# A change to a kernel

A Trainium2 kernel in Tile. Each change is traced through the code before it is run; then its result is given, and at the end why.

## The inputs

From the reference program:

~~~python
D_MODEL = 1024
BATCH = 1
SEQ = 1024
DEPTH = 1
DEC_BATCH = 8
DEC_SEQ = 1
PAST_LEN = 8192
PAGE_SIZE = 128
N_HEADS = 8
HEAD_DIM_K = 128
HEAD_DIM_V = 128
QK_DIM = N_HEADS * HEAD_DIM_K
V_DIM = N_HEADS * HEAD_DIM_V
QKV_DIM = 2 * QK_DIM + V_DIM
SHORT_CONV = 4
CHUNK = 64
CONF_DIM = D_MODEL // 2
CONF_CONV = 31
D_FF = 2816
FFN_CONV = 3
IN_COLS = QKV_DIM + V_DIM + 2 * N_HEADS + 2 * CONF_DIM + 2 * D_MODEL
NORM_EPS = 1e-6
kernel_name = "hybrid_gated_deltanet_conformer_convffn_step"
_first_inputs = setup_inputs
_narrow_inputs = setup_inputs
~~~

The reference program's inputs, by name, type and shape:

~~~text
x_prompt: float32 [1, 1024, 1024]
x_sample: float32 [8, 1, 1024]
state_delta: float32 [1, 8, 8, 128, 128]
state_qkv_conv: float32 [1, 8, 3, 3072]
state_conf_conv: float32 [1, 8, 30, 512]
state_ffn_conv: float32 [1, 8, 2, 5632]
norm_mix_w: float32 [1, 1024]
w_in: float32 [1, 1024, 7184]
conv_qkv_w: float32 [1, 4, 3072]
a_log: float32 [1, 8]
dt_bias: float32 [1, 8]
delta_norm_w: float32 [1, 128]
w_o_delta: float32 [1, 1024, 1024]
conf_conv_w: float32 [1, 31, 512]
conf_conv_b: float32 [1, 512]
conf_ln_w: float32 [1, 512]
conf_ln_b: float32 [1, 512]
w_o_conf: float32 [1, 512, 1024]
w_out: float32 [1, 1024, 1024]
norm_ffn_w: float32 [1, 1024]
w_up: float32 [1, 1024, 5632]
ffn_conv_w: float32 [1, 3, 5632]
ffn_conv_b: float32 [1, 5632]
w_down: float32 [1, 2816, 1024]
norm_final_w: float32 [1024]
~~~

## The kernel

This version passes the check below. Parts that the changes do not touch are left out, as marked.

~~~python
from contextlib import ExitStack
import numpy as np
import concourse.bass as bass
import concourse.tile as tile
from concourse import mybir
F32 = mybir.dt.float32
F32R = mybir.dt.float32r
I32 = mybir.dt.int32
AF = mybir.ActivationFunctionType
ALU = mybir.AluOpType
PSUM = bass.MemoryType.PSUM
DRAM = bass.MemoryType.DRAM
P = 128
D = 1024
KT = D // P
T = 1024
NB = 8
NT = T + NB
TH = 344
NTH = 3
NH = 8
NC = T // P
HB = 32
CONF = 512
CI = CONF // P
CW = 31
SC = 4
FF = 2816
NF = FF // P
FW = 3
EPS = 1e-6
Q = NT // 4
HB2 = 2 * Q
KH = KT // 2
FH = NF // 2
MAGIC = 1597463007.0
ZP = 3
QS = float(P) ** -0.5
C_ID = 0
C_TRI = 128
C_X0 = 256
C_MEAN = C_X0 + 256
C_N = C_MEAN + 128
C_MID = C_N
C_SUF = C_MID + 128
C_ALL = C_SUF + 128
IN_SHAPES = dict(
# ... lines 48 to 54 left out
OUT_SHAPES = dict(
# ... lines 56 to 58 left out
def body(tc, I, O):
    nc = tc.nc
    top = ExitStack()
    R = dict(reuse_waits="tile")
    def mul(out, a, b):
        nc.vector.tensor_tensor(out=out, in0=a, in1=b, op=ALU.mult)
    def add(out, a, b):
        nc.vector.tensor_tensor(out=out, in0=a, in1=b, op=ALU.add)
    def sub(out, a, b):
        nc.vector.tensor_tensor(out=out, in0=a, in1=b, op=ALU.subtract)
    def stt(out, a, s, b, op0, op1):
        nc.vector.scalar_tensor_tensor(out=out, in0=a, scalar=s, in1=b, op0=op0, op1=op1)
    def split(hi, lo, x):
        nc.scalar.copy(hi, x)
        sub(lo, x, hi.bitcast(F32))
    with top:
        top.enter_context(tc.manual_schedule(engines={mybir.EngineType.PE}))
        dram = top.enter_context(tc.tile_pool(name="dram", bufs=1, space=DRAM))
        cp = top.enter_context(tc.tile_pool(name="const", bufs=1, side="left", **R))
        wst, ast, mst = ExitStack(), ExitStack(), ExitStack()
        wp = wst.enter_context(tc.tile_pool(name="wp", bufs=2, side="left", **R))
        ap = ast.enter_context(tc.tile_pool(name="act", bufs=1, side="left", **R))
        mmp = mst.enter_context(tc.tile_pool(name="mmp", bufs=2, space=PSUM, **R))
        const = cp.tile([P, C_N], F32, name="const")
        ident = const[:, C_ID:C_ID + P]
        ones = cp.tile([P, P], F32, name="ones")
# ... lines 85 to 88 left out
        nrm = cp.tile([P, 3, KT], F32, name="nrm")
        th = [(t * TH, TH, TH if t < 2 else T - 2 * TH) for t in range(NTH)]
        def rsqrt(out, x, pool, shape, iters=3):
            t = pool.tile(shape, F32, tag="rs_t", name="rs_t")
            nc.vector.tensor_scalar(out=out.bitcast(I32), in0=x.bitcast(I32), scalar1=-0.5, scalar2=MAGIC,
                                    op0=ALU.mult, op1=ALU.add)
            for _ in range(iters):
                mul(t, out, out)
                stt(t, t, -0.5, x, ALU.mult, ALU.mult)
                stt(out, t, 1.5, out, ALU.add, ALU.mult)
# ... lines 99 to 114 left out
        def load_w(src, pool, htag="whi", ltag="wlo", bufs=3):
            kt = src.shape[1]
            hi = pool.tile([P, kt, P], F32R, tag=htag, name="whi", bufs=bufs)
            lo = pool.tile([P, kt, P], F32R, tag=ltag, name="wlo", bufs=bufs)
            return split_w(src, hi, lo)
        def split_w(src, hi, lo):
            kt = src.shape[1]
            for k in range(0, kt, 4):
                raw = wp.tile([P, 4, P], F32, tag="wraw", name="wraw")
                nc.sync.dma_start(raw, src[:, k:k + 4, :])
                nc.scalar.copy(hi[:, k:k + 4], raw)
                weng["e"].tensor_tensor(out=lo[:, k:k + 4], in0=raw, in1=hi[:, k:k + 4].bitcast(F32), op=ALU.subtract)
            return hi, lo
        def next_w():
            while wstate["i"] < wstate["n"] and len(wstate["ready"]) < 3:
                wstate["ready"].append(load_w(wlist[wstate["i"]], wp))
                wstate["i"] += 1
            return wstate["ready"].pop(0)
        bg = []
        def tick():
            for job in list(bg):
                if job["wait"] > 1:
                    job["wait"] -= 1
                    continue
                try:
                    job["wait"] = int(2 * (next(job["gen"]) or 1))
                except StopIteration:
                    job["done"] = True
                    bg.remove(job)
        def spawn(gen, wait=1):
            job = dict(gen=gen, wait=wait, done=False)
            bg.append(job)
            return job
        def finish(job):
            while not job["done"]:
                tick()
# ... lines 151 to 164 left out
        def mmtile():
            return mmp.tile([P, TH], F32, tag="mm", name="mm")
        cst = ExitStack()
        cf = cst.enter_context(tc.tile_pool(name="conf", bufs=1, side="left", **R))
        hhi = [ap.tile([P, KT, TH], F32R, tag=f"ahi{t}", name=f"hhi{t}") for t in range(NTH)]
        hlo = [ap.tile([P, KT, TH], F32R, tag=f"alo{t}", name=f"hlo{t}") for t in range(NTH)]
        def hrhs(t):
            return (lambda k: hhi[t][:, k, :]), (lambda k: hlo[t][:, k, :])
        def col_rsqrt_g(pool, ps1, ps2, acc, w, scale, wait=4, urgent=False):
# ... lines 174 to 176 left out
            r = pool.tile([P, nj], F32, tag="nrm_r", name="nrm_r", bufs=2)
            x = pool.tile([P, nj], F32, tag="nrm_x", name="nrm_x", bufs=2)
# ... lines 179 to 195 left out
        cqw = cp.tile([P, NH, 3, SC], F32, name="cqw")
        ccw = cp.tile([P, CI, CW], F32, name="ccw")
        ccv = cp.tile([P, 3, CI], F32, name="ccv")
        dnw = cp.tile([P, 1], F32, name="dnw")
        bab = cp.tile([16, 1], F32, name="bab")
        alog = cp.tile([P, NH], F32, name="alog")
        d_gc = dram.tile([2, NH * NC, P], F32, name="d_gc")
        d_dec = dram.tile([2, NB, NH], F32, name="d_dec")
        d_og = dram.tile([NH, P, T], F32, name="d_og")
        d_c = dram.tile([CI, P, T], F32, name="d_c")
        d_ga = dram.tile([KT, P, NT], F32, name="d_ga")
        d_gb = dram.tile([KT, P, NT], F32, name="d_gb")
        d_ch = dram.tile([CI, P, NT], F32, name="d_ch")
        d_vn = dram.tile([NH, NB, P], F32, name="d_vn")
        d_x1 = dram.tile([KT, P, NT], F32, name="d_x1")
        d_y = dram.tile([NF, P, NT], F32, name="d_y")
        hs = ExitStack()
        dp = hs.enter_context(tc.tile_pool(name="dp", bufs=1, side="right", **R))
        zdec = dp.tile([P, NH, NB], F32, name="zdec")
        cdec = dp.tile([P, CI, NB], F32, name="cdec")
        bdec = dp.tile([P, NB, NH], F32, name="bdec")
        adec = dp.tile([P, NB, NH], F32, name="adec")
        od = dp.tile([P, NH, NB], F32, name="od")
        ogd = dp.tile([P, NH, NB], F32, name="ogd")
        sgp = hs.enter_context(tc.tile_pool(name="sgp", bufs=4, side="right", **R))
# ... lines 221 to 223 left out
        hp = hstk.enter_context(tc.tile_pool(name="hp", bufs=1, side="right", **R))
        pst = hs.enter_context(tc.tile_pool(name="pst", bufs=3, space=PSUM, **R))
        psc = hs.enter_context(tc.tile_pool(name="psc", bufs=1, space=PSUM, **R))
        qpo = hp.tile([P, 24, SC - 1], F32, name="qpo")
        cpo = cf.tile([P, CI, CW - 1], F32, name="cpo")
        tt = hp.tile([P, NC, P], F32, name="tt")
        nc.gpsimd.memset(tt, 0.0)
        def trp():
            return pst.tile([P, 512], F32, tag="tr", name="tr")
        def load_x(t, between={}):
            t0 = t * TH
            slots = ((hp, "vs", 1), (hp, "am", 2), (hp, "vb", 1), (hp, "oo", 1)), \
                ((hp, "vT", 1), (hp, "ab", 1), (hp, "gr", 1), (hp, "Sb", 1)), \
                ((hp, "zT", 1), (hp, "am", 2), (hp, "pt", 2), (hp, "kt", 1))
            xs_ = [p.tile([P, 2, TH], F32, tag=g, name="xt", bufs=b) for p, g, b in slots[t]]
            for k in range(0, KT, 2):
                nc.sync.dma_start(xs_[k // 2], I["xT"][k:k + 2, :, t0:t0 + TH].rearrange("k p t -> p k t"))
                if k in between:
                    between[k]()
            return [xs_[k // 2][:, k % 2, :] for k in range(KT)]
        def apply1(t, xk, rb, pk=()):
            for k in range(KT):
                stt(xk[k], xk[k], nrm[:, 0, k:k + 1], rb, ALU.mult, ALU.mult)
                nc.scalar.copy(hhi[t][:, k, :], xk[k])
            for k in range(KT):
                ins = (nc.gpsimd if k in pk else nc.vector).tensor_tensor(
                    out=hlo[t][:, k, :], in0=xk[k], in1=hhi[t][:, k, :].bitcast(F32), op=ALU.subtract)
            return ins
        last = {}
        def norm1(t, xk, acc, wait):
            if wait:
                yield wait
            rb = yield from col_rsqrt_g(hp, trp, trp, acc, TH, 1.0 / D, 4, True)
            last[t] = apply1(t, xk, rb, () if t == 1 else (2, 4, 6))
        w0, w1, w2 = [[wp.tile([P, KT, P], F32R, tag=g, name=g, bufs=3) for g in ("whi", "wlo")] for _ in range(3)]
        raw0 = [wp.tile([P, 4, P], F32, tag="wraw", name="wraw") for _ in range(2)]
        raw1 = cf.tile([P, KT, P], F32, tag="cacc", name="raw1")
        raw2 = hp.tile([P, KT, P], F32, tag="kT", name="raw2", bufs=2)
        acc1, acc2 = [hp.tile([P, 2, TH], F32, tag="kT", name="accs", bufs=2)[:, i, :] for i in range(2)]
        acc0 = hp.tile([P, TH], F32, tag="xs", name="acc0")
        sqt = [hp.tile([P, TH], F32, tag="raw", name="sq", bufs=2) for _ in range(2)]
        qs = [hp.tile([P, 2, TH], F32, tag="qT", name="sq", bufs=2) for _ in range(2)]
        sqt += [qs[0][:, 0, :], qs[0][:, 1, :], qs[1][:, 0, :]]
        acc1b = qs[1][:, 1, :]
        def raw_load(i):
            return lambda: nc.sync.dma_start(raw0[i], wlist[0][:, 4 * i:4 * i + 4, :])
        def sq_add(acc, x, first, eng=nc.gpsimd):
            if first:
                nc.scalar.activation(acc, x, AF.Square)
                return
            sq = sqt.pop(0)
            sqt.append(sq)
            nc.scalar.activation(sq, x, AF.Square)
            eng.tensor_tensor(out=acc, in0=acc, in1=sq, op=ALU.add)
        def split_h(w, raw, i):
            split(w[0][:, 4 * i:4 * i + 4], w[1][:, 4 * i:4 * i + 4], raw)
        with tc.manual_schedule(engines={mybir.EngineType.DVE, mybir.EngineType.Activation}):
            dmy = hp.tile([P, 1], F32, tag="fx", name="dmy")
# ... lines 282 to 311 left out
        NG = NH * NC
        bcol = hp.tile([P, NH, NC], F32, name="bcol")
        gcc = hp.tile([P, NH, NC], F32, name="gcc")
        gam = hp.tile([P, NH, NC], F32, name="gam")
        eg = hp.tile([P, NH, NC], F32, name="eg")
        gl = hp.tile([P, NH, NC], F32, name="gl")
        def tiles3(todo):
            for t in range(NTH):
                for w, ev in todo:
                    ps = mmtile()
                    gemm(ps, w, hrhs(t), KT)
                    ev(t, ps, *th[t])
        def first_tiles(evs):
            rb0 = hp.tile([P, TH], F32, tag="zs", name="rb0")
            ws = []
            nj = {}
            def norm0():
                rb = yield from col_rsqrt_g(hp, trp, trp, acc0, TH, 1.0 / D, 4, True)
                nc.scalar.copy(rb0, rb)
            def renorm0():
                yield 6
                with tc.issue_after(last[2].ins):
                    apply1(0, x0, rb0, (2, 4, 6))
# ... lines 335 to 374 left out
        def beta_alpha(bas):
            scr = hp.tile([P, T], F32, tag="vs", name="scr")
            used = dict(n=0)
            cum = hp.tile([P, 2, P], F32, tag="kt", name="cum")
            nc.sync.dma_start(cum.rearrange("p a b -> p (a b)"), I["const"][:, C_N:C_ALL])
            mid, suf = cum[:, 0], cum[:, 1]
            def carve(*sh):
                n = int(np.prod(sh))
                o, used["n"] = used["n"], used["n"] + n
                v = scr[:, o:o + n]
                return v.rearrange("p (c e) -> p c e", e=sh[-1]) if len(sh) > 1 else v
# ... lines 386 to 443 left out
        def qkv_tile(h, j, dst, sq):
            w = cqw[:, h, j, :]
            raws = []
            def ev(t, ps, t0, n, npr):
                raw = hp.tile([P, SC - 1 + TH], F32, tag="raw", name="raw", bufs=2)
# ... lines 449 to 463 left out
        def z_tile(h, dst):
            def ev(t, ps, t0, n, npr):
                nc.scalar.activation(dst[:, t0:t0 + npr], ps[:, 0:npr], AF.Silu)
                if t == 2:
                    nc.scalar.activation(zdec[:, h, :], ps[:, npr:n], AF.Silu)
            tiles3([(next_w(), ev)])
        def glu_tiles(i):
            u = cf.tile([P, CW - 1 + T], F32, tag="u", name="u")
            stc = cf.tile([P, NB, CW], F32, tag="stc", name="stc")
# ... lines 473 to 475 left out
            def ev_b(t, ps, t0, n, npr, rb=None):
                sbs[t] = cf.tile([P, TH], F32, tag="sb", name="sb")
                if rb is not None:
                    mul(sbs[t], ps, rb)
                    ps = sbs[t]
                nc.scalar.activation(sbs[t], ps, AF.Tanh, scale=0.5)
                if rb is None:
                    nc.gpsimd.tensor_scalar(out=sbs[t], in0=sbs[t], scalar1=0.5, scalar2=0.5, op0=ALU.mult, op1=ALU.add)
            def ev_a(t, ps, t0, n, npr, rb=None):
                if rb is not None:
                    stt(sbs[t], sbs[t], 1.0, rb, ALU.add, ALU.mult)
                    stt(u[:, CW - 1 + t0:CW - 1 + t0 + npr], ps[:, 0:npr], 0.5, sbs[t][:, 0:npr], ALU.mult, ALU.mult)
                    return
                mul(u[:, CW - 1 + t0:CW - 1 + t0 + npr], ps[:, 0:npr], sbs[t][:, 0:npr])
                if t == 2:
                    mul(stc[:, :, CW - 1], ps[:, npr:n], sbs[t][:, npr:n])
# ... lines 492 to 497 left out
        def conf_conv(i, u, stc):
            nc.sync.dma_start(O["cs"][i], stc)
            acc = cf.tile([P, T], F32, tag="cacc", name="cacc")
# ... lines 501 to 511 left out
        CP = NT // 4
        def conf_norm():
            for q in range(4):
                t0 = q * CP
                c = cf.tile([P, CI, CP], F32, tag="u", name="c")
                scr = cf.tile([P, 3, CP], F32, tag="cacc", name="cscr")
# ... lines 518 to 540 left out
        def gate_ev(dst):
            def ev(t, ps, t0, n, npr):
                sg = sgp.tile([P, TH], F32, tag="sg", name="sg")
                nc.scalar.activation(sg, ps, AF.Tanh, scale=0.5)
                nc.scalar.dma_start(dst[:, t0:t0 + n], sg)
            return ev
        def gate(dst):
            tiles3([(next_w(), gate_ev(dst))])
        cs = [slice(c * P, (c + 1) * P) for c in range(NC)]
        def flip(src):
            ty = hp.tile([P, T], F32, tag="ty", name="ty")
            d_t = dram.tile([P, T], F32, tag="d_t", name="d_t", bufs=2)
            nc.vector.transpose(out=ty, in_=src.rearrange("p (c b r) -> p b c r", b=4, r=HB))
            nc.gpsimd.dma_start(d_t, ty)
            tv = hp.tile([P, T], F32, tag="ty", name="tv")
            dv = d_t.rearrange("(a r) (b x) -> b r a x", r=HB, b=4)
            for b in range(4):
                nc.gpsimd.dma_start(tv[HB * b:HB * (b + 1)].rearrange("p (a x) -> p a x", a=4), dv[b])
            return tv.rearrange("p (a c s) -> p c a s", a=4, c=NC)
        def turn(src):
            for half in range(2):
                g = trp()
                gv = g.rearrange("p (c i) -> p c i", i=P)
                for i in range(4):
                    nc.tensor.transpose(gv[:, i, :], src[:, cs[half * 4 + i]], ident)
                yield half, gv
        def sumsq(src, ss, h):
            if h in (0, NH - 1):
                for half, gv in turn(src):
                    for i in range(4):
                        c = half * 4 + i
                        jk = hp.tile([P, P], F32, tag="jk", name="jk")
# ... lines 573 to 577 left out
            for c in range(NC):
                jk = hp.tile([P, P], F32, tag="jk", name="jk")
                nc.scalar.activation(jk.rearrange("p (a s) -> p a s", a=4), tv[:, c], AF.Square,
                                     accum_out=ss[:, c:c + 1])
        def delta_a(X):
# ... lines 583 to 587 left out
            d_a = dram.tile([4, NC, HB, HB], F32, tag="d_a", name="d_a", bufs=2)
            d_x = dram.tile([HB, 4, NC, HB], F32, tag="d_x", name="d_x", bufs=2)
            gr = hp.tile([P, NC, P], F32, tag="gr", name="gr")
# ... lines 591 to 593 left out
            am = hp.tile([P, NC, P], F32, tag="am", name="am", bufs=2)
            for c in range(NC):
                nc.scalar.activation(am[:, c, :], gr[:, c, :], AF.Abs, bias=gcc[:, h, c:c + 1], scale=-1.0)
            yield 1
            nc.scalar.activation(am.rearrange("p c i -> p (c i)"), am.rearrange("p c i -> p (c i)"), AF.Exp, scale=-1.0)
            pt = hp.tile([P, NC, P], F32, tag="pt", name="pt", bufs=2)
            yield 1
            mul(pt, am, tri.unsqueeze(1).to_broadcast([P, NC, P]))
            X.update(gr=gr, am=am, pt=pt)
            yield 4
            ss = hp.tile([P, NC], F32, tag="ss", name="ss")
            for half in range(2):
                g = trp()
                gv = g.rearrange("p (c i) -> p c i", i=P)
                for i in range(4):
                    c = half * 4 + i
                    nc.tensor.matmul(gv[:, i, :], kT[:, cs[c]], kT[:, cs[c]], start=True, stop=True)
                for i in range(4):
                    c = half * 4 + i
                    jk = hp.tile([P, P], F32, tag="jk", name="jk")
                    nc.vector.scalar_tensor_tensor(out=jk, in0=gv[:, i, :], scalar=1.0, in1=ident, op0=ALU.mult,
                                                   op1=ALU.mult, accum_out=ss[:, c:c + 1])
                mul(am[:, 4 * half:4 * half + 4, :], gv, am[:, 4 * half:4 * half + 4, :])
                yield
            rk = hp.tile([P, NC], F32, tag="rk", name="rk")
            sc = hp.tile([P, 4, NC], F32, tag="sc", name="sc", bufs=2)
# ... lines 620 to 627 left out
            for c in range(NC):
                nc.scalar.activation(am[:, c, :], am[:, c, :], AF.Copy, scale=c1[:, c:c + 1])
            yield 2
            for b in range(4):
                nc.sync.dma_start(d_a[b].rearrange("c i j -> i c j"),
                                  am[HB * b:HB * (b + 1), :, HB * b:HB * (b + 1)])
            ab = hp.tile([P, HB, HB], F32, tag="ab", name="ab")
            for g in range(4):
                nc.sync.dma_start(ab[HB * g:HB * (g + 1)].rearrange("p i j -> p (i j)"),
                                  d_a.rearrange("b c i j -> (b c) (i j)"))
            xx = hp.tile([P, HB, 8], F32, tag="xx", name="xx")
            nc.gpsimd.tensor_copy(xx.rearrange("p i s -> p (i s)"), X0c)
            yield 4
            tmp = hp.tile([P, HB, 8], F32, tag="xt", name="xt")
# ... lines 642 to 648 left out
            xr = hp.tile([P, 8, HB], F32, tag="xt", name="xr")
# ... lines 650 to 652 left out
            dt = hp.tile([P, NC, HB], F32, tag="dt", name="dt")
# ... lines 654 to 658 left out
        def delta_q(X):
# ... lines 660 to 664 left out
            gr2 = hp.tile([P, NC, P], F32, tag="gr", name="gr2")
# ... lines 666 to 668 left out
            for half in range(2):
                g = trp()
                gv = g.rearrange("p (c i) -> p c i", i=P)
                for i in range(4):
                    c = half * 4 + i
                    nc.tensor.matmul(gv[:, i, :], kT[:, cs[c]], qT[:, cs[c]], start=True, stop=True)
                mul(pt[:, 4 * half:4 * half + 4, :], gv, pt[:, 4 * half:4 * half + 4, :])
                yield
            ss = hp.tile([P, NC], F32, tag="ss", name="ss")
# ... lines 678 to 681 left out
        def delta_b(X):
            h, kT, qT, vT = X["h"], X["kT"], X["qT"], X["vT"]
            while "qdone" not in X:
                yield
            am, pt = X["am"], X["pt"]
            brk, c1, nc1g, rqs = X["sc"]
            kt = hp.tile([P, NC, P], F32, tag="kt", name="kt")
            vs = hp.tile([P, NC, P], F32, tag="vs", name="vs")
            for src, dst, scl in ((vT, vs, brk), (kT, kt, eg[:, h, :])):
                if h in (0, NH - 1):
                    for half, gv in turn(src):
                        for i in range(4):
                            c = half * 4 + i
                            nc.scalar.activation(dst[:, c, :], gv[:, i, :], AF.Copy, scale=scl[:, c:c + 1])
                        yield
                    X["vt"] = True
# ... lines 698 to 700 left out
                for c in range(NC):
                    nc.scalar.activation(dst[:, c, :].rearrange("p (a s) -> p a s", a=4), tv[:, c], AF.Copy,
                                         scale=scl[:, c:c + 1])
                X["vt"] = True
            while "dt" not in X:
                yield
            dt, d_x = X["dt"], X["d_x"]
            for b in range(4):
                blk = slice(HB * b, HB * (b + 1))
                nc.vector.tensor_copy(tt[blk, :, blk], dt[blk])
            zp = trp()
            zv = zp[:, 0:256].rearrange("p (c i) -> p c i", i=HB)
            zs = hp.tile([P, NC, HB], F32, tag="zs", name="zs")
            xs = hp.tile([P, NC, HB], F32, tag="xs", name="xs")
            ev, odd = (slice(0, 32), slice(64, 96)), (slice(32, 64), slice(96, 128))
            nc.vector.transpose(out=xs.rearrange("p c i -> p (c i)"), in_=dt.rearrange("p c i -> p (c i)"))
            for c in range(NC):
                for e, o in zip(ev, odd):
                    nc.tensor.matmul(zv[e, c, :], am[o, c, e], dt[o, c, :], start=True, stop=True)
            with tc.high_priority():
                for e in ev:
                    nc.scalar.activation(zs[e], zv[e], AF.Copy, scale=-1.0)
            yield 2
            tp_ = trp()
            tv = tp_[:, 0:256].rearrange("p (c i) -> p c i", i=HB)
            for c in range(NC):
                for e in ev:
                    nc.tensor.matmul(tv[e, c, :], xs[e, c, :], zs[e, c, :], start=True, stop=True)
            with tc.high_priority():
                for e, o in zip(ev, odd):
                    nc.scalar.copy(tt[e, :, o], tv[e])
            yield 2
            t1p = trp()
            t1v = t1p.rearrange("p (c i) -> p c i", i=64)
            z2p = trp()
            z2v = z2p.rearrange("p (c i) -> p c i", i=64)
            for c in range(NC):
                nc.tensor.transpose(t1v[0:64, c, :], tt[0:64, c, 0:64], ident[0:64, 0:64])
            for c in range(NC):
                nc.tensor.matmul(z2v[0:64, c, :], am[64:128, c, 0:64], tt[64:128, c, 64:128], start=True, stop=True)
            t1 = hp.tile([64, NC, 64], F32, tag="zs", name="t1")
            z2 = hp.tile([64, NC, 64], F32, tag="xs", name="z2")
            with tc.high_priority():
                nc.scalar.copy(t1, t1v[0:64])
                nc.scalar.activation(z2, z2v[0:64], AF.Copy, scale=-1.0)
            yield 2
            t2p = trp()
            t2v = t2p.rearrange("p (c i) -> p c i", i=64)
            for c in range(NC):
                nc.tensor.matmul(t2v[0:64, c, :], t1[:, c, :], z2[:, c, :], start=True, stop=True)
            with tc.high_priority():
                nc.scalar.copy(tt[0:64, :, 64:128], t2v[0:64])
# ... lines 753 to 756 left out
            S = None
            oo = hp.tile([P, NC, P], F32, tag="oo", name="oo")
            ms = hp.tile([P, NC], F32, tag="ms", name="ms", bufs=2)
            for c in range(NC):
                if c > 0:
                    pk = psc.tile([P, P], F32, tag="ch", name="pk")
                    nc.tensor.matmul(pk, kT[:, cs[c]], S, start=True, stop=True)
                    with tc.high_priority():
                        stt(vs[:, c, :], pk, nc1g[:, c:c + 1], vs[:, c, :], ALU.mult, ALU.add)
                    yield 1.5
                pv = psc.tile([P, P], F32, tag="ch", name="pv")
                nc.tensor.matmul(pv, tt[:, c, :], vs[:, c, :], start=True, stop=True)
                vn = hp.tile([P, P], F32, tag="vn", name="vn", bufs=2)
                with tc.high_priority():
                    nc.scalar.copy(vn, pv)
                po = psc.tile([P, P], F32, tag="o", name="po")
                if c > 0:
                    nc.tensor.matmul(po, qT[:, cs[c]], S, start=True, stop=False)
                yield 1
                psS = psc.tile([P, P], F32, tag="S", name="psS")
                nc.tensor.matmul(psS, kt[:, c, :], vn, start=True, stop=True)
                Sn = hp.tile([P, P], F32, tag="S", name="S", bufs=2)
                with tc.high_priority():
                    if c > 0:
                        stt(Sn, S, gl[:, h, c:c + 1], psS, ALU.mult, ALU.add)
                    else:
                        nc.vector.tensor_copy(Sn, psS)
                nc.tensor.matmul(po, pt[:, c, :], vn, start=c == 0, stop=True)
                S = Sn
                nc.scalar.activation(oo[:, c, :], po, AF.Square, accum_out=ms[:, c:c + 1])
                nc.scalar.copy(oo[:, c, :], po)
                yield 1.5 if c else 2
            nc.sync.dma_start(O["dp"][:, h, :], S)
            X.update(oo=oo, ms=ms, chained=True)
            X["fin"] = spawn(delta_c(X))
        def delta_c(X):
# ... lines 793 to 795 left out
            f = hp.tile([P, NC], F32, tag="f", name="f", bufs=2)
            x = hp.tile([P, NC], F32, tag="fx", name="fx")
# ... lines 798 to 803 left out
            for c in range(NC):
                nc.scalar.activation(oo[:, c, :], oo[:, c, :], AF.Copy, scale=f[:, c:c + 1])
            yield 2
            if 0 < h < NH - 1:
# ... lines 808 to 818 left out
            for qr in range(4):
                g = trp()[:, 0:256]
                gv = g.rearrange("p (c i) -> p c i", i=P)
                for i in range(2):
                    c = qr * 2 + i
                    nc.tensor.transpose(gv[:, i, :], oo[:, c, :], ident)
                og = oo[:, 2 * qr:2 * qr + 2, :].rearrange("p c i -> p (c i)")
                sl = slice(256 * qr, 256 * qr + 256)
                stt(og, g, dnw, zT[:, sl], ALU.mult, ALU.mult)
                if h == NH - 1:
# ... lines 829 to 833 left out
        def decode(h, sq_):
            nc.sync.dma_start(O["qs"][h], sq_)
            Sb = hp.tile([P, NB, P], F32, tag="Sb", name="Sb")
            nc.sync.dma_start(Sb, I["sdel"][h])
            qd = hp.tile([P, 3, NB], F32, tag="qd", name="qd")
            pr = hp.tile([P, 3, NB, SC], F32, tag="prd", name="prd")
# ... lines 840 to 843 left out
            kq = hp.tile([P, 2, NB], F32, tag="kq", name="kq")
            s2 = hp.tile([P, 2, NB], F32, tag="s2", name="s2")
            r = hp.tile([P, 16], F32, tag="rd", name="rd")
            nc.scalar.activation(s2, qd[:, 0:2, :], AF.Square)
            yield 8
            ps = trp()
            nc.tensor.matmul(ps[:, 0:16], ones, s2.rearrange("p a b -> p (a b)"), start=True, stop=True)
            x = hp.tile([P, 16], F32, tag="xd", name="xd")
            nc.vector.tensor_scalar(out=x, in0=ps[:, 0:16], scalar1=EPS, scalar2=None, op0=ALU.add)
# ... lines 853 to 855 left out
            dk = hp.tile([P, NB], F32, tag="dk", name="dk")
            mul(dk, kq[:, 0], kq[:, 1])
            yield 10
            ps = trp()
            nc.tensor.matmul(ps[:, 0:NB], ones, dk, start=True, stop=True)
            up = ps[:, 16:32].rearrange("p (b j) -> p b j", j=2)
            for b in range(NB):
                yield
                nc.tensor.matmul(up[:, b, :], Sb[:, b, :], kq[:, :, b], start=True, stop=True)
            vn = hp.tile([P, NB], F32, tag="vnd", name="vnd")
            t2 = hp.tile([P, NB], F32, tag="t2d", name="t2d")
# ... lines 867 to 872 left out
            yield 4
            vp = trp()
            nc.tensor.transpose(vp[0:NB, 0:P], vn, ident)
            vr = hp.tile([NB, P], F32, tag="ol", name="vr")
            nc.scalar.copy(vr, vp[0:NB, 0:P])
            nc.sync.dma_start(d_vn[h], vr)
            vb = hp.tile([P, NB, P], F32, tag="vb", name="vb")
# ... lines 880 to 882 left out
            for b in range(NB):
                yield
                nc.scalar.activation(vb[:, b, :], vb[:, b, :], AF.Copy, scale=kq[:, 0, b:b + 1])
                stt(Sb[:, b, :], Sb[:, b, :], adec[:, b, h:h + 1], vb[:, b, :], ALU.mult, ALU.add)
            nc.sync.dma_start(O["ds"][h], Sb)
            Xs[h]["dec"] = True
        def decode_end():
            X = Xs[NH - 1]
            while not ("dec" in X and "merged" in X and "zd" in X):
                yield
            so = hp.tile([P, NH, NB], F32, tag="xx", name="so")
            nc.scalar.activation(so, od, AF.Square)
            yield 3
            ps3 = trp()
            nc.tensor.matmul(ps3[:, 0:64], ones, so.rearrange("p a b -> p (a b)"), start=True, stop=True)
            x2 = hp.tile([P, 64], F32, tag="xt", name="x2")
            r2 = hp.tile([P, NH, NB], F32, tag="dt", name="r2")
# ... lines 900 to 905 left out
        def og_split(h):
            for o in (0, 512):
                v = oglo[h][:, o:o + 512]
                nc.scalar.copy(oghi[h][:, o:o + 512], v.bitcast(F32))
                sub(v, v.bitcast(F32), oghi[h][:, o:o + 512].bitcast(F32))
        def og_load():
            slots = (("Sb", "vb"), ("kT", "am"), ("qT", "pt"), ("gr", "ab"), ("am", "vT"), ("kt", "vs"), ("tt", "kT"),
                     ("qT", "pt"))
            X, W = Xs[NH - 1], Xs[NH - 2]
            ready = (lambda: "dec" in X, lambda: "chained" in W, lambda: "chained" in W,
                     lambda: "qdone" in X and "dt" in X, lambda: "merged" in X) + (lambda: "chained" in X,) * 3
            for h in range(NH):
                while not ready[h]():
                    yield
                for i, og in enumerate((oghi, oglo)):
                    g = slots[h][i]
                    og[h] = hp.tile([P, NT], F32R, tag=g, name="og", bufs=dict(kT=2, qT=2, pt=2, am=2).get(g, 1))
# ... lines 923 to 933 left out
        def chain_b():
            for h in range(NH):
                while len(Xs) <= h:
                    yield
                yield from delta_b(Xs[h])
        def wait_x(h, key):
            while h >= 0 and key not in Xs[h]:
                tick()
        gdst = [d[m] for d in (d_ga, d_gb) for m in range(KT)]
        def z_next(h):
            wait_x(h - 1, "done")
            zT = hp.tile([P, T], F32, tag="zT", name="zT")
            z_tile(h, zT)
            Xs[h]["zT"] = zT
        conv = None
        bas = hp.tile([16, NT], F32, tag="pt", name="bas", bufs=2)
        def ev_ba(t, ps, t0, n, npr, rb=None):
            d, src = bas[:, t0:t0 + n], ps[0:16, :]
            if rb is not None:
                mul(d, src, rb[0:16])
                src = d
            nc.scalar.activation(d, src, AF.Identity, bias=bab)
            if t == NTH - 1:
                jb.append(spawn(beta_alpha(bas)))
        for h in range(NH):
# ... lines 959 to 970 left out
            sq_ = hp.tile([P, 3, NB, SC], F32, tag="stq", name="stq", bufs=2)
            nc.sync.dma_start(sq_, I["sqkv"][h])
            wait_x(h - 2, "chained")
            kT = hp.tile([P, T], F32, tag="kT", name="kT", bufs=2)
            qkv_tile(h, 1, kT, sq_)
            X = dict(h=h, kT=kT)
            ja = spawn(delta_a(X))
            wait_x(h - 2, "chained")
            qT = hp.tile([P, T], F32, tag="qT", name="qT", bufs=2)
# ... lines 980 to 982 left out
            vT = hp.tile([P, T], F32, tag="vT", name="vT")
# ... lines 984 to 993 left out
        def conf_tail():
            while not conv["done"]:
                yield
            yield from conf_norm()
# ... lines 998 to 1006 left out
        def mview(i, b, k, sl):
            return mt[i, b][k // 2][:, k % 2, sl]
        c0st = ExitStack()
        chi, clo = [None] * NTH, [None] * NTH
        def split_c(t):
            for k in range(CI):
                split(chi[t][k], clo[t][k], clo[t][k].bitcast(F32))
        def load_c0():
            pool = c0st.enter_context(tc.tile_pool(name="c0", bufs=1, side="left", **R))
            for v, nm in ((chi, "chi"), (clo, "clo")):
                ct = pool.tile([P, CI, TH], F32R, name=nm)
                v[0] = [ct[:, k, :] for k in range(CI)]
            nc.sync.dma_start(ct.bitcast(F32), d_ch[:, :, 0:TH].rearrange("i p t -> p i t"))
            split_c(0)
        def load_c(t):
            for v, og in ((chi, oghi), (clo, oglo)):
                v[t] = [og[k][:, 0:TH] for k in range(CI * (t - 1), CI * t)]
            for k in range(CI):
                nc.sync.dma_start(clo[t][k].bitcast(F32), d_ch[k, :, t * TH:(t + 1) * TH])
        for m in range(KT):
            w = next_w()
            for t, (t0, n, npr) in enumerate(th):
                sa = sgp.tile([P, TH], F32, tag="sg", name="sga")
# ... lines 1030 to 1039 left out
            if m == KT - 2:
# ... lines 1041 to 1043 left out
                mp1 = wst.enter_context(tc.tile_pool(name="mrg1", bufs=1, side="left", **R))
                mp0 = m0st.enter_context(tc.tile_pool(name="mrg0", bufs=1, side="left", **R))
                for i, v in ((0, "h"), (1, "l")):
                    mt[i, 1] = [mp1.tile([P, 2, HB2], F32R, tag=f"m{v}{k}", name=f"m{v}1") for k in range(KH)]
                    mt[i, 0] = [mp0.tile([P, 2, HB2], F32R, tag=f"m{v}{k}", name=f"m{v}0") for k in range(KH)]
                load_c0()
        sas = (("raw", 2), ("zs", 1), ("raw", 2), ("xs", 1))
        for m in range(KT):
            w = next_w()
            for t, (t0, n, npr) in enumerate(th):
                sg = sgp.tile([P, TH], F32, tag="sg", name="sgb")
                nc.sync.dma_start(sg, d_gb[m, :, t0:t0 + TH])
                g, bufs = sas[(NTH * m + t) % 4]
                sa = hp.tile([P, TH], F32, tag=g, name="sa", bufs=bufs)
# ... lines 1058 to 1074 left out
        tp0 = fst.enter_context(tc.tile_pool(name="tp0", bufs=1, side="right", **R))
        tmpp = fst.enter_context(tc.tile_pool(name="tmpp", bufs=1, side="right", **R))
        xp1 = nst.enter_context(tc.tile_pool(name="xp1", bufs=1, side="right", **R))
        nsp = nst.enter_context(tc.tile_pool(name="nsp", bufs=1, side="right", **R))
        xst = ExitStack()
        xp0 = xst.enter_context(tc.tile_pool(name="xp0", bufs=1, side="right", **R))
        pwst = ExitStack()
        pw = pwst.enter_context(tc.tile_pool(name="pw", bufs=3, space=PSUM, **R))
        psn2 = pst2.enter_context(tc.tile_pool(name="psn2", bufs=1, space=PSUM, **R))
        xpool = [xp0, xp1]
        ORD = (("a11", "b11"), ("s2", "t2"), ("a12", "b21"), ("s3", "t3"), ("s1", "t1"), ("a22", "t4"), ("s4", "n22"))
        mk = {}
        def slot(b, v, nm, n, w, name):
            if b == 0:
                return tp0.tile([P, n, w], F32R, tag=f"{v}_{nm}", name=name)
            i = [o for _, o in ORD].index(nm)
            if i < 3:
                return wp.tile([P, n, w], F32R, tag="whi" if v == "h" else "wlo", name=name, bufs=3)
            return mp1.tile([P, n, w], F32R, tag=f"m{v}{i - 3}", name=name)
        That, Tlot = [{}, {}], [{}, {}]
        X = [None] * 2
        nacc = {}
        def norm_ps():
            v = psn2.tile([P, 2, 512], F32, tag="nrm", name="nrm_b").rearrange("p a b -> p (a b)")
            return (lambda: v[:, 640:645]), (lambda: v)
        def sq_acc(pool, t, src, m, w):
            if m == 0:
                nacc[t] = pool.tile([P, w], F32, tag="nacc", name="nacc", bufs=1)
                nc.scalar.activation(nacc[t], src, AF.Square)
            else:
                sq = pool.tile([P, w], F32, tag="nsq", name="nsq", bufs=2)
                nc.scalar.activation(sq, src, AF.Square)
                add(nacc[t], nacc[t], sq)
        def combos(b, apply):
            x = X[b]
            def put(nm, k2, hi_src, scale, lo_fn):
                if k2 == 0:
                    That[b][nm] = slot(b, "h", nm, KH, Q, f"h_{nm}")
                    Tlot[b][nm] = slot(b, "l", nm, KH, Q, f"l_{nm}")
                h, l = [v[b][nm][:, 2 * k2:2 * k2 + 2, :] for v in (That, Tlot)]
                if scale is None:
                    nc.scalar.copy(h, hi_src)
                    sub(l, hi_src, h.bitcast(F32))
                else:
                    nc.scalar.activation(h, hi_src, AF.Copy, scale=scale)
                    stt(l, hi_src, scale, h.bitcast(F32), ALU.mult, ALU.subtract)
# ... lines 1121 to 1130 left out
            for k2 in range(2):
                apply((KH + 2 * k2, KH + 2 * k2 + 1))
                sub(q[0, 0, k2], q[0, 1, k2], q[0, 0, k2])
                t2.append(tmpp.tile([P, 2, Q], F32, tag="ttmp", name="t2", bufs=2))
# ... lines 1135 to 1152 left out
        def norm2(b):
            yield 3
            p1, p2 = norm_ps()
            rb = yield from col_rsqrt_g(nsp, p1, p2, nacc[b], HB2, 1.0 / D)
            def apply(ks):
                for k in ks:
                    stt(X[b][:, k, :], X[b][:, k, :], nrm[:, 1, k:k + 1], rb, ALU.mult, ALU.mult)
            yield from combos(b, apply)
        wo = {}
        def load_wo(i):
            if i < 2 * KT:
                wo[i] = load_w(I["wout"][i % KT], wp)
# ... lines 1165 to 1167 left out
        raws, sums = {}, {}
        wq = {}
        rawn = dict(i=0)
        def raw_tile(n, name):
            rawn["i"] += 1
            if rawn["i"] % 5 < 2:
                return wp.tile([P, n, P], F32, tag="wraw", name=name)
            return up_.tile([P, n, P], F32, tag="raw", name=name, bufs=3)
        def get_raw(f):
            if f > NF:
                return
            for nm, i, h in (("a11", 1, 0), ("a21", 0, 0), ("a22", 0, 1), ("a12", 1, 1)):
                r = raw_tile(KH, "raw")
                nc.sync.dma_start(r, I["wup"][2 * (f % NF) + i][:, KH * h:KH * h + KH, :])
                raws[f, nm] = r
        def get_sum(f, nm):
            if (f, nm) not in sums:
                s_ = up_.tile([P, KH, P], F32, tag=nm, name=nm, bufs=1)
                x, y = dict(s1=("a21", "a22"), s3=("a11", "a21"), s2=("s1", "a11"), s4=("s2", "a12"))[nm]
                add(s_, (raws.get((f, x)) if x[0] == "a" else sums[f, x]), raws[f, y])
                sums[f, nm] = s_
            return sums[f, nm]
        def get_wq(f, j):
# ... lines 1191 to 1199 left out
            h = up_.tile([P, KH, P], F32R, tag="uhi", name="uhi", bufs=7)
            l = up_.tile([P, KH, P], F32R, tag="ulo", name="ulo", bufs=7)
# ... lines 1202 to 1205 left out
        for b in range(2):
            X[b] = xpool[b].tile([P, KT, HB2], F32, name=f"x{b}")
            for m in range(KT):
# ... lines 1209 to 1220 left out
                ps = pw.tile([P, 2, 512], F32, tag="mm", name="mm")
# ... lines 1222 to 1229 left out
                if b == 1 and m == KT - 5:
                    finish(n2j[0])
                    xst.close()
                    up_ = ust.enter_context(tc.tile_pool(name="upw", bufs=1, side="left", **R))
# ... lines 1234 to 1237 left out
        def prod(f, j, z, bs, start, stop):
            wh, wl = wq[f, j]
            nm = ORD[j][1]
            for b in bs:
                n = 0
                for k in range(KH):
                    for w, r in ((wh, That), (wl, That), (wh, Tlot)):
                        nc.tensor.matmul(z[:, b, 0:Q], w[:, k, :], r[b][nm][:, k, :], start=start and n == 0,
                                         stop=n == 3 * KH - 1, skip_group_check=True)
                        n += 1
                        if n % 4 == 0:
                            tick()
        get_raw(1)
        pt_ = tmpp
        def small(f):
            return [pt_.tile([P, 2, Q], F32, tag=g, name=g, bufs=1) for g in ("p1s", "u2", "u3")]
        alt = dict(i=0, pool=None)
        def ptile():
            alt["i"] += 1
            if alt["pool"] is not None and alt["i"] % 4 == 0:
                return alt["pool"].tile([P, 2, 512], F32, tag="mm", name="mm")
            return pw.tile([P, 2, 512], F32, tag="mm", name="mm")
        fp_ = None
        def views(raw):
            return raw[:, FW - 1:FW - 1 + NT].rearrange("p (b h c) -> p b h c", b=2, h=2)
        class Tile_:
            pass
        def begin(f):
            u = Tile_()
            u.f, u.x, u.y, u.z, u.o = f, ptile(), ptile(), ptile(), 0
            u.p1s, u.u2, u.u3 = small(f)
            return u
        def outs(u):
            u.rg = fp_.tile([P, FW - 1 + NT], F32, tag="rg", name="rg")
            u.rv = fp_.tile([P, FW - 1 + NT], F32, tag="rv", name="rv")
            nc.gpsimd.memset(u.rg[:, 0:FW - 1], 0.0)
            nc.gpsimd.memset(u.rv[:, 0:FW - 1], 0.0)
            u.vg, u.vv = views(u.rg), views(u.rv)
        halo = {}
        def outs_half(u, b):
            for i, v, w in ((0, "rg", "vg"), (1, "rv", "vv")):
                r = tmpp.tile([P, FW - 1 + HB2], F32, tag=f"{v}h", name=v)
                if b == 0:
                    nc.gpsimd.memset(r[:, 0:FW - 1], 0.0)
                    halo[i] = tmpp.tile([P, FW - 1], F32, tag=f"halo{i}", name="halo")
                else:
                    nc.gpsimd.tensor_copy(r[:, 0:FW - 1], halo[i])
                setattr(u, v, r)
                setattr(u, w, r[:, FW - 1:].rearrange("p (b h c) -> p b h c", b=1, h=2))
            u.o = -b
        def e_p1(u, so, s):
            nc.scalar.copy(u.p1s[:, s, :], u.x[:, s, 0:Q])
        def e_u2(u, so, s):
            sub(u.u2[:, s, :], u.y[:, s, 0:Q], u.p1s[:, s, :])
        def e_c11(u, so, s):
            nc.scalar.copy(u.vv[:, so, 0, :], u.x[:, s, 0:Q])
        def e_u3(u, so, s):
            sub(u.u3[:, s, :], u.y[:, s, 0:Q], u.p1s[:, s, :])
        def e_c22(u, so, s):
            add(u.vg[:, so, 1, :], u.z[:, s, 0:Q], u.u3[:, s, :])
        def e_c21(u, so, s):
            sub(u.vg[:, so, 0, :], u.y[:, s, 0:Q], u.p1s[:, s, :])
        def e_c12(u, so, s):
            stt(u.vv[:, so, 1, :], u.z[:, s, 0:Q], -1.0, u.u2[:, s, :], ALU.mult, ALU.subtract)
        EV = (e_p1, e_u2, e_c11, e_u3, e_c22, e_c21, e_c12)
        DST = ("x", "y", "x", "y", "z", "y", "z")
        FIRST = (True, True, False, False, True, False, False)
        LAST = (False, False, True, False, False, True, True)
        def stage(u, j, bs, ev=True):
            prod(u.f, j, getattr(u, DST[j]), bs, FIRST[j], LAST[j])
            if ev:
                with tc.high_priority():
                    EV[j](u, slice(u.o + bs[0], u.o + bs[-1] + 1), slice(bs[0], bs[-1] + 1))
        def taps(i, raw, acc, n, last=True):
            nc.scalar.activation(acc, raw[:, FW - 1:FW - 1 + n], AF.Identity, bias=cfb[:, i:i + 1], scale=cfw[:, i, 2:3])
            for j in (1, 0):
                stt(acc, raw[:, j:j + n], cfw[:, i, j:j + 1], acc, ALU.mult, ALU.add)
            if last:
                nc.gpsimd.tensor_copy(fpo[:, i, :], raw[:, n:n + FW - 1])
                nc.scalar.copy(stf[:, i, :, FW - 1], raw[:, FW - 1 + n:FW - 1 + n + NB])
            else:
                nc.gpsimd.tensor_copy(halo[i], raw[:, n:n + FW - 1])
        def activate(u, t0=0, t1=T):
            f, n = u.f % NF, t1 - t0
            ag = fp_.tile([P, NT], F32, tag="ag", name="ag")[:, 0:n]
            av = fp_.tile([P, NT], F32, tag="av", name="av", bufs=2)[:, 0:n]
            taps(2 * f, u.rg, ag, n, t1 == T)
            nc.scalar.activation(ag, ag, AF.Silu)
            taps(2 * f + 1, u.rv, av, n, t1 == T)
            mul(av, av, ag)
            nc.sync.dma_start(d_y[f, :, t0:t1], av)
# ... lines 1329 to 1345 left out
        alt["pool"] = pwst.enter_context(tc.tile_pool(name="pw2", bufs=1, space=PSUM, **R))
        alt["i"] = 3
        fp_ = fst.enter_context(tc.tile_pool(name="ffn", bufs=1, side="right", **R))
        stf = fp_.tile([P, 2 * NF, NB, FW], F32, name="stf")
        cfw = fp_.tile([P, 2 * NF, FW], F32, name="cfw")
        cfb = fp_.tile([P, 2 * NF], F32, name="cfb")
        fpo = fp_.tile([P, 2 * NF, FW - 1], F32, name="fpo")
# ... lines 1353 to 1368 left out
        def load_y(t, c):
            b, nm = slots[(8 * t + c) % 14]
            n = min(3, NF - 3 * c)
            yh, yl = slot(b, "h", nm, n, TH, "yh"), slot(b, "l", nm, n, TH, "yl")
            raw = yl.bitcast(F32)
            nc.sync.dma_start(raw, d_y[3 * c:3 * c + n, :, t * TH:(t + 1) * TH].rearrange("f p t -> p f t"))
            nc.scalar.copy(yh, raw)
            sub(yl, raw, yh.bitcast(F32))
            yt[t, c] = (yh, yl)
        LAG = 3
# ... lines 1379 to 1386 left out
        def load_d():
            if not wseq:
                return
            t, m, c = wseq.pop(0)
            n = min(KH, NF - KH * c)
            raw = raw_tile(n, "draw")
            nc.sync.dma_start(raw, I["wdn"][m][:, KH * c:KH * c + n, :])
            wh = up_.tile([P, n, P], F32R, tag="uhi", name="wdh", bufs=7)
            wl = up_.tile([P, n, P], F32R, tag="ulo", name="wdl", bufs=7)
            split(wh, wl, raw)
            wdt[t, m, c] = (wh, wl)
# ... lines 1398 to 1415 left out
        def decode():
            nc.sync.dma_start(O["fp"], fpo)
            nc.sync.dma_start(O["fs"], stf)
            pr = fp_.tile([P, 2 * NF, NB, FW], F32, tag="rg", name="fpr")
            mul(pr, stf, cfw.unsqueeze(2).to_broadcast([P, 2 * NF, NB, FW]))
            dacc = fp_.tile([P, 2 * NF, NB], F32, tag="ag", name="dacc")
# ... lines 1422 to 1424 left out
            yd = fp_.tile([P, NF, NB], F32, tag="rv", name="yd")
# ... lines 1426 to 1429 left out
        mm2 = fst.enter_context(tc.tile_pool(name="mm2", bufs=6, space=PSUM, **R))
        psn3 = fst.enter_context(tc.tile_pool(name="psn3", bufs=1, space=PSUM, **R))
        XN = (("av", 2), ("av", 2), ("ag", 1), ("rv", 1), ("rg", 1))
        xn = {}
        def xn_(t, m):
            i = 3 * t + m // 3
            if (t, m // 3) not in xn:
                tag, bufs = XN[i % 5]
                xn[t, m // 3] = fp_.tile([P, 3, TH], F32, tag=tag, name="xn", bufs=bufs)
            return xn[t, m // 3][:, m % 3, :]
        def sq_acc2(t, src, m):
            if m == 0:
                nacc[t] = tmpp.tile([P, TH], F32, tag="p1s", name="nacc", bufs=1)
                nc.scalar.activation(nacc[t], src, AF.Square)
            else:
                sq = tmpp.tile([P, TH], F32, tag=("u2", "u3")[m % 2], name="nsq", bufs=1)
                nc.scalar.activation(sq, src, AF.Square)
                add(nacc[t], nacc[t], sq)
        def final(t):
            t0, n, _ = th[t]
            yield 1
            v = psn3.tile([P, 2, 512], F32, tag="nrm", name="nrm_b")
            rb = yield from col_rsqrt_g(tmpp, lambda: v[:, 1, 0:3], lambda: v[:, 0, :], nacc[t], TH, 1.0 / D, 2)
            for m in range(KT):
                stt(xn_(t, m), xn_(t, m), nrm[:, 2, m:m + 1], rb, ALU.mult, ALU.mult)
                nc.sync.dma_start(O["y"][m, :, t0:t0 + n], xn_(t, m))
                if t < 2:
                    yield 0.5
        chain, fj = {}, None
        for i, (t, m, h) in enumerate(seq):
            t0 = t * TH
            if h == 0:
                chain[t, m] = mm2.tile([P, TH], F32, tag="mm", name="mm")
            if h == 1:
                xs = tmpp.tile([P, TH], F32, tag="ttmp", name="xs", bufs=2)
# ... lines 1465 to 1517 left out
    def tiles(w):
        k, m = w.shape
        return np.ascontiguousarray(w.reshape(k // P, P, m // P, P).transpose(2, 1, 0, 3))
    def chan(v):
        return np.moveaxis(v.reshape(v.shape[:-1] + (-1, P)), -1, 0)
# ... lines 1523 to 1526 left out
    def pair(v):
        return v.reshape(v.shape[:-1] + (2, NF, P)).swapaxes(-3, -2).reshape(v.shape)
    def pad(v):
        return np.concatenate([v, np.zeros(v.shape[:-1] + (1,), np.float32)], -1)
# ... lines 1531 to 1553 left out
    def rows(v):
        return np.moveaxis(v, 0, -1)
    def unpair(v):
        return v.reshape(v.shape[:-1] + (NF, 2, P)).swapaxes(-3, -2).reshape(v.shape)
    def pstate(v):
        x = v.transpose(2, 1, 0)
        return x.reshape(1, 1, x.shape[0], -1)
    def sstate(v):
        x = v[:, :, :, 1:].transpose(2, 3, 1, 0)
        return x.reshape(1, x.shape[0], x.shape[1], -1)
# ... lines 1564 to 1574 left out
def kernel(**inputs):
    import concourse.bacc as _bacc
    from concourse.bass_utils import run_bass_kernel_spmd as _run
    arrays = _layout(inputs)
    nc = _bacc.Bacc("TRN2", target_bir_lowering=False, num_devices=1)
    ins = {k: nc.dram_tensor("in_" + k, a.shape, F32, kind="ExternalInput").ap() for k, a in arrays.items()}
    outs = {k: nc.dram_tensor("out_" + k, s, F32, kind="ExternalOutput").ap() for k, s in OUT_SHAPES.items()}
    with tile.TileContext(nc) as tc:
        body(tc, ins, outs)
    r = _run(nc, [{"in_" + k: a for k, a in arrays.items()}], core_ids=[0])
    return _unlayout({k: r.results[0]["out_" + k] for k in OUT_SHAPES})
~~~

## The check

Each version is built for the chip and then run in the instruction-level simulator with its race detector on. The run must end, and the outputs must be finite and agree with the reference within bounds. A version can fail by a data race, a semaphore race, a deadlock, NaN or inf, wrong values, a read of memory that it has not written, or a refusal by the build. The simulator fills memory that was never written with NaN and refuses most reads of bytes that still belong to an earlier tile. Tile gives a tile its slot at its first write; tiles of one tag take their slots in the order in which the code first writes them, while other ready work may be reordered; a deadlock over slots is found when the kernel is built. The race detector takes semaphore waits and drains, with what follows from them, as order. Queue order serves between TensorE's matmuls and transposes, except in the row-tile case below; on another engine it does not order a compute instruction's write after an earlier compute instruction's read, whatever the distance. It also counts as data races, when nothing orders them, two engines on one PSUM bank and 32-partition quadrant, reads included; two matmuls from different row tiles of one tiling mode into one bank and quadrant; and two Pool instructions in which different Q7 cores both read or both write the same 16 partitions, the cores being counted from each operand's start partition. A wait on an engine's compute instruction covers its earlier compute instructions. Most reads of SBUF or PSUM bytes last written under another tensor's name are refused, padding included.

## Change 1, to the kernel above

~~~diff
--- before.py
+++ after.py
@@ -731,25 +731,31 @@
                     nc.scalar.copy(tt[e, :, o], tv[e])
             yield 2
             t1p = trp()
-            t1v = t1p.rearrange("p (c i) -> p c i", i=64)
+            t1v = t1p[:, 0:256].rearrange("p (c i) -> p c i", i=64)
             z2p = trp()
-            z2v = z2p.rearrange("p (c i) -> p c i", i=64)
+            z2v = z2p[:, 0:256].rearrange("p (c i) -> p c i", i=64)
+            lh = slice(0, 64), slice(64, 128)
             for c in range(NC):
-                nc.tensor.transpose(t1v[0:64, c, :], tt[0:64, c, 0:64], ident[0:64, 0:64])
+                nc.tensor.matmul(t1v[lh[c % 2], c // 2, :], tt[0:64, c, 0:64], ident[0:64, 0:64], start=True, stop=True,
+                                 skip_group_check=True)
             for c in range(NC):
-                nc.tensor.matmul(z2v[0:64, c, :], am[64:128, c, 0:64], tt[64:128, c, 64:128], start=True, stop=True)
-            t1 = hp.tile([64, NC, 64], F32, tag="zs", name="t1")
-            z2 = hp.tile([64, NC, 64], F32, tag="xs", name="z2")
+                nc.tensor.matmul(z2v[lh[c % 2], c // 2, :], am[64:128, c, 0:64], tt[64:128, c, 64:128], start=True,
+                                 stop=True, skip_group_check=True)
+            t1 = hp.tile([P, NC // 2, 64], F32, tag="zs", name="t1")
+            z2 = hp.tile([P, NC // 2, 64], F32, tag="xs", name="z2")
             with tc.high_priority():
-                nc.scalar.copy(t1, t1v[0:64])
-                nc.scalar.activation(z2, z2v[0:64], AF.Copy, scale=-1.0)
+                nc.scalar.copy(t1, t1v)
+                nc.scalar.activation(z2, z2v, AF.Copy, scale=-1.0)
             yield 2
             t2p = trp()
-            t2v = t2p.rearrange("p (c i) -> p c i", i=64)
+            t2v = t2p[:, 0:256].rearrange("p (c i) -> p c i", i=64)
             for c in range(NC):
-                nc.tensor.matmul(t2v[0:64, c, :], t1[:, c, :], z2[:, c, :], start=True, stop=True)
+                nc.tensor.matmul(t2v[lh[c % 2], c // 2, :], t1[lh[c % 2], c // 2, :], z2[lh[c % 2], c // 2, :], start=True,
+                                 stop=True, skip_group_check=True)
+            tv2 = tt[0:64, :, 64:128].rearrange("p (c a) i -> p a c i", a=2)
             with tc.high_priority():
-                nc.scalar.copy(tt[0:64, :, 64:128], t2v[0:64])
+                nc.scalar.copy(tv2[:, 0], t2v[lh[0]])
+                nc.vector.tensor_copy(tv2[:, 1], t2v[lh[1]])
             X["merged"] = True
             yield 2
             while h > 0 and not Xs[h - 1].get("free"):
~~~

### Trace

1. The diff is one hunk in `delta_b`, taken in order.
- `t1v`, `z2v`: views shrink to columns 0:256 of their `trp()` tiles (pool `pst`, tag "tr", bufs=3), shape [128, 4, 64].
- `lh`: partition halves 0:64 and 64:128.
- t1 loop: `transpose` becomes a `matmul` with `ident[0:64, 0:64]`, output `t1v[lh[c % 2], c // 2, :]`.
- z2 loop: same operands, output `z2v[lh[c % 2], c // 2, :]`.
- `t1`, `z2` (tags "zs", "xs"): [64, 8, 64] becomes [128, 4, 64].
- The two ScalarE evacuations cover all 128 partitions.
- `t2v`: view [128, 4, 64]; operands and output all sliced by `lh[c % 2]`.
- `tv2`: a view of `tt[0:64, :, 64:128]`; one ScalarE copy becomes a ScalarE copy and a VectorE copy.

2. Banks and space. `trp()` gives [128, 512] fp32, 2048 bytes per partition, one bank. The number of `trp()` calls is still three (`t1p`, `z2p`, `t2p`), first written in the same order, so the order in which the tag's tiles take their slots is unchanged. `t1` and `z2` drop from 8·64·4 = 2048 to 4·64·4 = 1024 bytes per partition. Their tags also hold [P, TH] tiles of 1376 bytes. Nothing grows, and no new slot wait arises.

3. The t1 loop. Does the matmul give the transpose? It computes `lhsT.T @ rhs` = `tt[0:64, c, 0:64].T @ I`, which is the transpose, in fp32 products with 1.0 and 0.0. `tt[0:64, c, 0:64]` holds the diagonal blocks from `tensor_copy(tt[blk, :, blk], dt[blk])`, the block from `scalar.copy(tt[e, :, o], tv[e])`, and zeros from `memset(tt, 0.0)`, so nothing unwritten is multiplied.
- c=0: partitions 0:64, columns 0:64.
- c=1: partitions 64:128, columns 0:64.
- c=4: partitions 0:64, columns 128:192.
- c=7: partitions 64:128, columns 192:256.
Both operands start at partition 0 on every trip: row tile 0, column tile 0 or 64. One row tile means queue order serves between these matmuls.

4. Written-bits. Every matmul has `start=True, stop=True`. Trip c=2 clears the bits of quadrants 0-1 of the bank, covering the columns of c=0. The Trainium skill, "PSUM — Partial Sum Buffer", states that such a start clears bits and leaves data, and that the data stays readable. No matmul accumulates here, so the result of c=0 survives. The eight trips fill all of [128, 256], so `nc.scalar.copy(t1, t1v)` reads written words only.

5. The z2 loop. `am[64:128, c, 0:64]` and `tt[64:128, c, 64:128]` both start at partition 64: row tile 64 on every trip. The output alternates between column tiles 0 and 64 with the same columns as in step 3. Could the t1 loop (row tile 0) and this loop (row tile 64) meet in one bank? `t1p` and `z2p` are two tiles: while both are live they sit in different slots and different banks, and if `z2p` takes the slot of `t1p` after its evacuation, its first write waits on the release of `t1p`.

6. The evacuations of `t1v` and `z2v` are both on ScalarE, start at partition 0, and match in shape: [128, 4, 64] to [128, 4, 64]. Each follows its eight matmuls through a tracked read-after-write. Chunk c lands at `t1[lh[c % 2], c // 2, :]` and `z2[lh[c % 2], c // 2, :]`, under those names, before the t2 loop reads them.

7. The t2 loop is the first place where two row tiles write one bank.
- c=0: operands at 0:64, tile (0, 0), output quadrants 0-1, columns 0:64.
- c=1: operands at 64:128, tile (64, 64), output quadrants 2-3, columns 0:64.
- c=2: tile (0, 0), quadrants 0-1, columns 64:128.
- c=7: tile (64, 64), quadrants 2-3, columns 192:256.
Do two row tiles write one bank and quadrant? The same `lh[c % 2]` slices output and operands, so row tile 0 writes only quadrants 0-1 and row tile 64 only quadrants 2-3. The check counts row tiles as racing "into one bank and quadrant". The vendor's sentence quoted on the PSUM page names the whole bank, while its measured collision is per bank and quadrant, as the check's rule is. No quadrant is shared, and the bytes are disjoint. The tile positions match the start partitions of operands and output.

8. Slot reuse by `t2p`. It may take a bank last written by another row tile (`tp_` or a tile of another job). Its first write waits on the release of the earlier tile, which depends on that tile's readers; those readers had waited on its matmuls. The order rests on semaphore waits.

9. The view `tv2`. `"p (c a) i -> p a c i"` with a=2 splits the chunk index as 2·c' + a. `tv2[:, 0]` is chunks 0, 2, 4, 6 and `tv2[:, 1]` is chunks 1, 3, 5, 7, each [64, 4, 64], with step 256 elements and inner run 64. `t2v[lh[0]]` holds chunk 2·j at index j, and `t2v[lh[1]]` holds chunk 2·j+1. Chunk 5 was written to partitions 64:128, index 2, and is copied to `tv2[:, 1][:, 2]` = `tt[0:64, 5, 64:128]`. The mapping agrees with the old copy.

10. Two engines on the bank of `t2p`. ScalarE reads quadrants 0-1 and VectorE reads quadrants 2-3: disjoint quadrants, so the two reads do not collide under the check's rule. Can the ScalarE read overlap a TensorE write in its own quadrants? It depends on c=0, 2, 4, 6, the only writers there; c=7 writes quadrants 2-3. The VectorE read depends on c=7, the last writer of its quadrants. Tile also serializes different engines on one bank within a tensor.

11. Legality of `nc.vector.tensor_copy(tv2[:, 1], t2v[lh[1]])`. It has one PSUM input, fp32, at partitions 64:128, and an SBUF output at 0:64. Both starts are quadrant boundaries and both spans are 64. The Trainium skill, "VectorE: DVE Perf Modes", names the refusal for differing starts among two SBUF inputs; its hang needs two SBUF inputs as well. This copy has no SBUF input. The page on DVE state counts channels from each start partition. An explicit rule on a 64-partition shift is something the Trainium skill does not say, so some doubt stays here.

12. Hazards on `tt`. The two copies write disjoint chunks. Earlier readers of `tt[0:64, :, 64:128]` are the previous head's `matmul(pv, tt[:, c, :], ...)` on TensorE, a cross-engine write-after-read that Tile tracks. The VectorE neighbours `tensor_copy(tt[blk, :, blk], ...)` write other blocks. The later `pv` matmul for c=1 now waits on VectorE through the read-after-write. No wait is removed. Lines 753 to 756 are partly left out.

13. Weighing. Values, coverage and slots trace clean. The riskiest new accesses are the t2 matmuls from two row tiles into one bank, closed by `t2v[lh[c % 2], c // 2, :]` tying each row tile to its own quadrants, and the two-engine evacuation, closed by `lh[0]` against `lh[1]`. The remaining doubts are a refusal of the shifted VectorE copy or a stricter bank rule. The forecast is that the version passes.

Verdict before the run: it passes the check (chance of passing: 80 in 100).

### Result

The version passed the check. It also gave the right result on a Trainium2 chip.

## Why change 1 passed

A near version failed with a data race:

~~~text
PsumBankConflict: PSUM bank conflict (core 0): PE WRITE(tr_2179) and the earlier PE WRITE(tr_2179) both use PSUM bank 2, partitions 0-31, and nothing orders them: the earlier instruction is PE instruction #994 and engine PE is only synchronized with PE instructions through #971. PSUM collision: two Tensor Engine matmuls from different row tiles (stationary operands at SBUF partitions 0 and 64, tiling mode 64x64) write the same PSUM bank quadrant (partitions 0-63 and 0-63) without ordering. The PE array runs different row tiles of one tiling mode concurrently; on trn2 this is NRT error 1004 (PSUM_COLLISION) at 4 or more fp32 columns per matmul and silently wrong sums at 1-2 columns.
[cut]
~~~

From that version to this one:

~~~diff
--- before.py
+++ after.py
@@ -733,5 +733,6 @@
             t1p = trp()
             t1v = t1p[:, 0:256].rearrange("p (c i) -> p c i", i=64)
-            z2v = t1p[:, 256:512].rearrange("p (c i) -> p c i", i=64)
+            z2p = trp()
+            z2v = z2p[:, 0:256].rearrange("p (c i) -> p c i", i=64)
             lh = slice(0, 64), slice(64, 128)
             for c in range(NC):
~~~

The change packs eight chunks into each [128, 256] PSUM view, two to each 64-column range, one on each partition half, so it could break where matmuls from two row tiles meet in one bank. The rule comes from the near version's message and agrees with the Trainium skill, "PSUM — Partial Sum Buffer": two matmuls from different row tiles of one tiling mode collide on one bank and quadrant, and queue order does not separate them.

The t1 loop reads `tt[0:64, c, 0:64]` (row tile 0). The z2 loop reads `am[64:128, c, 0:64]` (row tile 64). Both write `lh[c % 2]`, so both cover all four quadrants. In the near version `z2v = t1p[:, 256:512]` put both loops in one bank, on disjoint columns. Its message names one tile, `tr_2179`, twice, with stationary operands at partitions 0 and 64 and both outputs on partitions 0-63. Among the printed loops, that fits only an even chunk of the t1 loop against an even chunk of the z2 loop; the message does not name the chunks. The line `z2p = trp()` gives z2 its own tile: its own bank while `t1p` is live, and a wait on the release of `t1p` if it takes that slot.

The t2 loop does put two row tiles in the bank of `t2p`. There `lh[c % 2]` slices operands and output alike: row tile 0 writes partitions 0-63 and row tile 64 writes 64-127, so no quadrant is shared.

The trace in hindsight. Steps 5 and 7 decided it: step 5 named the separate tiles `t1p` and `z2p`, and step 7 tied each row tile to its own quadrants. The opening sentence of step 7 holds only within the hunk: the unchanged `zv` loop (operands at partitions 32 and 96) and `tv` loop (operands at 0 and 64) already write one bank from two row tiles, on disjoint quadrants, in the version that passes. The build and the right result on a chip settle the doubt of step 11: the VectorE copy from partitions 64:128 to 0:64 was accepted and gave right values. They also answer the whole-bank doubt of steps 7 and 13 for this kernel; whether those matmuls overlapped in time is not shown. Step 6 inferred the layout match and it holds. Step 12 noted left-out lines and did not rest on them.

To carry over. When matmul outputs are packed into a shared PSUM tile, list for each matmul the start partition of its stationary operand and the quadrants it writes.
